# A change to a kernel

A Trainium2 kernel in raw Bass. Each change is traced through the code before it is run; then its result is given, and at the end why.

## The inputs

From the reference program:

~~~python
D_MODEL = 1024
BATCH = 1
SEQ = 256
DEPTH = 2
DEC_BATCH = 8
DEC_SEQ = 8
PAST_LEN = 1024
PAGE_SIZE = 128
N_A_LAYERS = DEPTH // 2
N_B_LAYERS = DEPTH - N_A_LAYERS
H_A = 8
DK_A = D_MODEL // (2 * H_A)
DV_A = D_MODEL // H_A
QK_W = H_A * DK_A
V_W = H_A * DV_A
IN_A_W = 2 * QK_W + 2 * V_W + 2 * H_A
CHUNK = 64
H_B = 8
HD_B = D_MODEL // H_B
QB_W = H_B * HD_B
BLOCK = 256
TOPK = 3
Q_BLOCK = 64
D_FF = 4 * D_MODEL
ALPHA = (2.0 * DEPTH) ** 0.25
BETA = (8.0 * DEPTH) ** -0.25
LN_EPS = 1e-5
F32 = jnp.float32
kernel_name = "yoco_mlstm_moba_decoder_step"
_drawn_inputs = setup_inputs
def setup_inputs(seed: int = 0) -> dict:
    key = jax.random.key(seed)
    ks = jax.random.split(key, 20)
    nrm = jax.random.normal
    n_pages = PAST_LEN // PAGE_SIZE
    n_used = DEC_BATCH * n_pages
    n_pool = (5 * n_used + 3) // 4
    page_table = jax.random.permutation(ks[0], n_pool)[:n_used].reshape(DEC_BATCH, n_pages).astype(jnp.int32)
    x_prompt = nrm(ks[1], (BATCH, SEQ, D_MODEL), F32)
    x_sample = nrm(ks[2], (DEC_BATCH, DEC_SEQ, D_MODEL), F32)
    state_C = 0.5 * nrm(ks[3], (N_A_LAYERS, DEC_BATCH, H_A, DK_A, DV_A), F32)
    state_n = nrm(ks[4], (N_A_LAYERS, DEC_BATCH, H_A, DK_A), F32)
    state_m = nrm(ks[5], (N_A_LAYERS, DEC_BATCH, H_A), F32)
    cache_k = nrm(ks[6], (n_pool, PAGE_SIZE, H_B, HD_B), F32)
    cache_v = nrm(ks[7], (n_pool, PAGE_SIZE, H_B, HD_B), F32)
    in_scale = jnp.concatenate([jnp.ones((2 * QK_W,), F32), jnp.full((V_W,), BETA, F32),
                                jnp.ones((V_W + 2 * H_A,), F32)]) * (D_MODEL ** -0.5)
    w_in_a = nrm(ks[8], (N_A_LAYERS, D_MODEL, IN_A_W), F32) * in_scale
    b_gate_a = jnp.concatenate([0.1 * nrm(ks[9], (N_A_LAYERS, H_A), F32),
                                3.0 + jax.random.uniform(ks[10], (N_A_LAYERS, H_A), F32, 0.0, 3.0)], axis=-1)
    w_out_a = nrm(ks[11], (N_A_LAYERS, V_W, D_MODEL), F32) * (V_W ** -0.5 * BETA)
    w_q_b = nrm(ks[12], (N_B_LAYERS, D_MODEL, QB_W), F32) * (D_MODEL ** -0.5)
    w_out_b = nrm(ks[13], (N_B_LAYERS, QB_W, D_MODEL), F32) * (QB_W ** -0.5 * BETA)
    kv_scale = jnp.concatenate([jnp.ones((QB_W,), F32), jnp.full((QB_W,), BETA, F32)]) * (D_MODEL ** -0.5)
    w_kv = nrm(ks[14], (D_MODEL, 2 * QB_W), F32) * kv_scale
    w_up = nrm(ks[15], (DEPTH, D_MODEL, D_FF), F32) * (D_MODEL ** -0.5)
    w_down = nrm(ks[16], (DEPTH, D_FF, D_MODEL), F32) * (D_FF ** -0.5 * BETA)
    ln_g = 1.0 + 0.02 * nrm(ks[17], (DEPTH, 2, D_MODEL), F32)
    ln_b = 0.02 * nrm(ks[18], (DEPTH, 2, D_MODEL), F32)
    return {"x_prompt": x_prompt, "x_sample": x_sample, "state_C": state_C, "state_n": state_n,
            "state_m": state_m, "cache_k": cache_k, "cache_v": cache_v, "page_table": page_table,
            "w_in_a": w_in_a, "b_gate_a": b_gate_a, "w_out_a": w_out_a, "w_q_b": w_q_b,
            "w_out_b": w_out_b, "w_kv": w_kv, "w_up": w_up, "w_down": w_down,
            "ln_g": ln_g, "ln_b": ln_b}
def setup_inputs(seed=0):
    import zlib
    import numpy as np
    out = dict(_drawn_inputs(seed))
    spreads = {}
    factors = {}
    for name, (base, spread) in spreads.items():
        noise = np.random.default_rng([zlib.crc32(name.encode()), seed]).standard_normal(out[name].shape)
        drawn = base * np.exp(spread * noise) if base else spread * noise
        out[name] = jnp.asarray(drawn.astype(out[name].dtype))
    for name, factor in factors.items():
        out[name] = (out[name] * factor).astype(out[name].dtype)
    return out
~~~

## The kernel

This version passes the check below. Parts that the changes do not touch are left out, as marked.

~~~python
import numpy as np
import concourse.bass as bass
from concourse import mybir
from contextlib import ExitStack
F32 = mybir.dt.float32
F32R = mybir.dt.float32r
I32 = mybir.dt.int32
ALU = mybir.AluOpType
ACT = mybir.ActivationFunctionType
AX = mybir.AxisListType
DM = 1024
# ... lines 12 to 22 stand in the diff
QSCALE = 128.0 ** -0.5
Q_QK, Q_V, Q_O, Q_WOA, Q_MLP0, Q_WK, Q_WV, Q_WQ, Q_WOB, Q_MLP1, N_QUADS = 0, 1, 2, 3, 4, 12, 13, 14, 15, 16, 24
UPS = [Q_MLP0 + 2 * g for g in range(4)] + [Q_MLP1 + 2 * g for g in range(4)]
ACT_QUADS = sorted([Q_QK, Q_V, Q_O, Q_WK, Q_WV, Q_WQ] + UPS)
NT = 8 * N_QUADS
RAW, SPL = 4, 4
SLOPES = [2.0 ** -(h + 1) for h in range(H)]
def constants():
    p = np.arange(128)
    ident = np.eye(128, dtype=np.float32)
# ... lines 33 to 56 left out
    slope = sl[4 * np.arange(2)[None, :] + j[:, None]]
# ... lines 58 to 67 left out
def bcast(ap, axis, n):
    v = ap.unsqueeze(axis)
    shape = list(v.shape)
    shape[axis] = n
# ... lines 72 to 74 left out
        self.eng, self.sem, self.n, self.shift = eng, sem, 0, 0
# ... lines 76 to 79 left out
def evac(t):
    q = t // 8
    mine = q in ACT_QUADS
    before = sum(1 for x in range(q) if (x in ACT_QUADS) == mine)
    return (0 if mine else 1), 8 * before + t % 8 + 1
def build(nc, x_prompt, x_sample, state_C, state_n, state_m, cache_k, cache_v, page_table,
# ... lines 86 to 89 left out
    with ctx:
        at = [nc.sbuf_base + (-nc.sbuf_base) % 64]
        top = nc.sbuf_usable_end
        def put(name, shape, dt=F32, where=at):
            size = 4 * int(np.prod(shape[1:]))
            t = nc.alloc_sbuf_tensor_at(name, shape, dt, offset=where[0])
            where[0] += size + (-size) % 32
            assert where[0] <= top, (name, where[0], top)
            return t
        raw2_at = at[0] + 2 * 8192
        raw = [put(f"raw{i}", [128, 8, 256]) for i in range(RAW)]
# ... lines 101 to 106 stand in the diff
        HH = put("h_hi", [128, NC8, T], F32R)
        HL = put("h_lo", [128, NC8, T], F32R)
        QA = put("q_attn", [128, H, T], F32, qk_at)
# ... lines 110 to 115 stand in the diff
        SQ = put("xx", [128, T])
        base = put("base", [128, 264])
        ident, ones, bmask = base[:, 0:128], base[:, 128:256], base[:, 256:264]
        lnT = put("ln_cols", [128, 64])
        bg = put("b_gate", [40, 1])
        table = put("page_table", [1, NB * PAGES], I32)
        phase_const = [at[0]]
        cat = put("attn_tables", [128, 384 + 1024 + 256 + 2 + 8])
        dist, keys, bias_own = cat[:, 0:384], cat[:, 384:1408], cat[:, 1408:1664]
        slope, nidx = cat[:, 1664:1666], cat[:, 1666:1674]
# ... lines 126 to 128 left out
        phase = at[0]
# ... lines 130 to 137 left out
        WGL = put("wg_lo", [128, 8, 128], F32R, ewk)
# ... lines 139 to 157 left out
        m0 = small[:, 0:8]
        ael = small[:, 8:16]
        mnew = small[:, 16:25]
        atr = put("a_rows", [8, TS], F32, a)
# ... lines 162 to 178 stand in the diff
        var = put("ln_var", [128, T], F32, ln_at)
# ... lines 180 to 200 stand in the diff
        def sem(name):
            return ctx.enter_context(nc.semaphore(name))
        s_raw = [sem(f"raw_loaded{i}") for i in range(RAW)]
        s_hi, s_lo, s_mm = sem("w_hi_split"), sem("w_lo_split"), sem("tile_done")
        s_ev = [sem("act_emptied"), sem("dve_emptied")]
        s_x, s_base, s_ml, s_gw, s_ln, s_n0, s_c0, s_at, s_tab = [
            sem(n) for n in ("x_in", "base_in", "mlstm_in", "gate_w_in", "ln_in", "n0_in", "c0_in", "attn_in", "table_in")]
        s_m0 = sem("m0_in")
        s_xt, s_xh, s_xl, s_xf = sem("x_turned"), sem("x_hi_done"), sem("x_lo_done"), sem("x_copied")
        s_lnt, s_lnc = sem("ln_turned"), sem("ln_copied")
        s_d, s_a, s_p = sem("dve_own"), sem("act_own"), sem("pool_own")
        s_gz, s_gh, s_gl, s_gp = sem("gate_zeroed"), sem("gate_hi"), sem("gate_lo"), sem("gate_done")
        s_gabs, s_gln, s_mt, s_emn, s_wsl, s_ws, s_al, s_aex = [
            sem(n) for n in ("gate_abs", "gate_log", "m_rows", "emn_rows", "ws_log", "ws_rows", "a_log", "a_rows_done")]
        s_colp, s_col = sem("cols_turned"), sem("cols_copied")
        s_bcp, s_bc = sem("pairs_cast"), sem("pairs_used")
        s_vt, s_vc = sem("v_turned"), sem("v_copied")
        s_sp, s_D, s_E, s_W = sem("mS_done"), sem("decay_log"), sem("decay_exp"), sem("weights_done")
        s_emp, s_emc, s_num, s_hg, s_hh, s_hl = [
            sem(n) for n in ("emn_cast", "emn_copied", "num_done", "gated", "h_hi_done", "h_lo_done")]
        s_kt, s_wk, s_km, s_cp, s_cadd, s_np, s_nadd = [
            sem(n) for n in ("k_tokens", "wsk_done", "wsk_masked_done", "c_product", "c_added", "n_product", "n_added")]
        s_cae = sem("c_decayed")
        s_sq = sem("relu_squared")
        s_st, s_lnp, s_var, s_rs, s_t, s_F, s_al2 = [
            sem(n) for n in ("sums_done", "stats_cast", "var_done", "rstd_guess", "centred", "ln_out", "x_scaled")]
        s_tp, s_tc, s_tv = sem("turn_done"), sem("turn_copied"), sem("v_turn_copied")
# ... lines 228 to 245 stand in the diff
        win = w_in_a[0]
        def wsrc(u):
            q, j = u // 4, u % 4
            c = 256 * j
            w, c0 = {Q_QK: (win, 0), Q_V: (win, 1024), Q_O: (win, 2048), Q_WOA: (w_out_a[0], 0),
                     Q_WK: (w_kv, 0), Q_WV: (w_kv, 1024), Q_WQ: (w_q_b[0], 0), Q_WOB: (w_out_b[0], 0)}[q]
            return lhs_k(w[:, c0 + c:c0 + c + 256])
        @block.sync
        def _(sp):
            def load_unit(u, src, more=0):
                if isinstance(more, int) and u < RAW:
                    pass
                else:
                    sp.wait_ge(s_lo, 2 * (u - RAW) + 2 + 2 * more)
                sp.dma_start(raw[u % RAW][:, :, :], src).then_inc(s_raw[u % RAW], 16)
            sp.dma_start(base[:, :], c_base).then_inc(s_base, 16)
            sp.dma_start(VT[:, 0:2, :], x_prompt[0].rearrange("(t p) c -> p t c", p=128)).then_inc(s_x, 16)
# ... lines 263 to 276 left out
            sp.dma_start(table[:, :], page_table.rearrange("b p -> (b p)").unsqueeze(0)).then_inc(s_tab, 16)
# ... lines 278 to 283 left out
            def mlp_loads(first, m):
                with sp.Fori(0, 4) as g:
                    for j in range(4):
                        load_unit(4 * first + j, lhs_k(w_up[m][:, bass.ds(g * 1024 + 256 * j, 256)]), 8 * g)
                    for j in range(4):
                        load_unit(4 * first + 4 + j,
                                  lhs_k(w_down[m][bass.ds(g * 1024, 1024), 256 * j:256 * j + 256]), 8 * g)
            mlp_loads(Q_MLP0, 0)
            for u in range(4 * Q_WK, 4 * Q_WK + 4):
                load_unit(u, wsrc(u))
# ... lines 294 to 330 stand in the diff
            mm = nc.tensor.matmul
            def dense(t, hi, lo, chunk_ready=None, turn=0, ev_shift=0, wait_ev=True):
                if wait_ev and t >= 2:
                    e, n = evac(t - 2)
                    pe.wait_ge(s_ev[e], n + ev_shift)
                pe.wait_ge(s_lo, t + 1 + 16 * turn)
                out = ps[t % 2][:, 0:T]
                for k in range(8):
                    if chunk_ready is not None:
# ... lines 340 to 342 left out
                    last = mm(out, WL[t % SPL][:, k, :], hi[:, k, :], start=False, stop=(k == 7))
                last.then_inc(s_mm, 1)
# ... lines 345 to 350 left out
            for n in range(8):
# ... lines 352 to 354 left out
                bank = ps[2 + n % 2]
# ... lines 356 to 361 left out
            for k in range(8):
# ... lines 363 to 365 left out
                last = mm(ps[5][:, 0:T], WGL[:, k, :], XH[:, k, :], start=False, stop=(k == 7))
# ... lines 367 to 370 left out
            for j in range(4):
                last = nc.tensor.transpose(ps[7][:, 352 + 8 * j:360 + 8 * j], n0[:, 128 * j:128 * j + 128],
# ... lines 373 to 380 left out
            for j in range(4):
                s = sel[:, (8 + j) * 128:(9 + j) * 128]
                mm(ps[7][:, 64 + 64 * j:128 + 64 * j], s, atr[:, :], start=True, stop=True)
                last = mm(ps[7][:, 320 + 8 * j:328 + 8 * j], s, ael, start=True, stop=True)
# ... lines 385 to 430 left out
            def state_step(i):
# ... lines 432 to 446 left out
                if 4 <= i < 8:
                    j = i - 4
                    pe.wait_ge(s_km, j + 1)
                    for half in range(2):
                        bank = ps[6 + half]
                        if j >= 1:
                            pe.wait_ge(s_cadd, 2 * j - 1 + half)
                        for bb in range(4):
                            b = 4 * half + bb
                            for h2 in range(2):
                                h = 2 * j + h2
                                last = mm(bank[64 * h2:64 * h2 + 64, 128 * bb:128 * bb + 128],
# ... lines 459 to 481 left out
            def kv_turn(i):
                n = i % 8
                if i < 8:
                    pe.wait_ge(s_ev[0], evac(8 * Q_WK + n)[1])
                    src = KA[:, n, :]
                else:
                    pe.wait_ge(s_ev[0], evac(8 * Q_WV + n)[1])
                    src = FR[n % 2]
# ... lines 490 to 513 left out
            def p_out(h):
                pe.wait_ge(s_pTc, h + 1)
                pe.wait_ge(s_tv, 8)
                if h >= 1:
                    pe.wait_ge(s_pA, h)
                c = slice(128 * h, 128 * h + 128)
                mm(ps[6][:, 0:256], VT[:, 0, c], PTt[h % 2][:, 0:256], start=True, stop=True)
                mm(ps[6][:, 128:256], VT[:, 1, c], PTt[h % 2][:, 256:384], start=False, stop=True,
                   skip_group_check=True).then_inc(s_pV, 1)
            def p_step(i):
                if 0 <= i - 2 < H:
                    p_out(i - 2)
                if 0 <= i - 1 < H:
                    p_turn(i - 1)
                if 0 <= i < H:
                    p_scores(i)
            for n in range(8):
                dense(8 * Q_WQ + n, XH, XL)
                if n == 0:
# ... lines 533 to 627 stand in the diff
            ln_stats(2)
            mlp(Q_MLP1, 32, 40)
            ln_stats(3)
            for n in range(8):
# ... lines 632 to 634 left out
                turn3(ps[4 + n % 2], X[:, n, :]).then_inc(s_tp, 1)
        @block.scalar
        def _(act):
# ... lines 638 to 738 left out
            def ln(l, last=False):
# ... lines 740 to 742 left out
                for n in range(8):
# ... lines 744 to 746 left out
                    src = LT[(n // 2) % 2][:, n % 2, :]
# ... lines 748 to 813 left out
            def p_copy(h):
# ... lines 815 to 817 left out
                A(PTt[h % 2][:, :], ps[3][:, 0:384], ACT.Copy).then_inc(s_pTc, 1)
            def p_step(i):
                if 0 <= i - 2 < H:
                    act.wait_ge(s_pV, i - 2 + 1)
                    A(AT[:, i - 2, :], ps[6][:, 0:256], ACT.Copy).then_inc(s_pA, 1)
                if 0 <= i - 1 < H:
                    p_copy(i - 1)
                if 0 <= i < H:
                    p_exp(i)
            for n in range(8):
                t = 8 * Q_WQ + n
                A(QA[:, n, :], tile(t), ACT.Copy, scale=QSCALE).then_inc(s_ev[0], 1)
                split(t + 4)
                p_step(n - 1)
                if n == 3:
# ... lines 833 to 884 stand in the diff
            ln(2)
            act.wait_ge(s_al2, 24)
            mlp_last(Q_MLP1)
            ln(3, True)
            ys = y_sample.rearrange("b t c -> (b t) c")
            for n in range(8):
                i = 16 + n
                act.wait_ge(s_tp, i + 1)
                act.wait_ge(s_to[n % 2], 32 * 4 + 32 * (n // 2))
                A(KO[n % 2][:, 0:2, :], ps[4 + n % 2][:, 0:256].rearrange("p (t c) -> p t c", t=2), ACT.Copy)
                A(KO[n % 2][0:64, 2, :], ps[4 + n % 2][0:64, 256:384], ACT.Copy).then_inc(s_tc, 1)
                act.wait_ge(s_tc, 8 + n + 1)
                act.dma_start(y_prompt[0, :, 128 * n:128 * n + 128].rearrange("(t p) d -> p t d", p=128),
                              KO[n % 2][:, 0:2, :]).then_inc(s_to[n % 2], 16)
                act.dma_start(ys[:, 128 * n:128 * n + 128], KO[n % 2][0:64, 2, :]).then_inc(s_to[n % 2], 16)
            for i in range(2):
                act.wait_ge(s_to[i], 32 * 8)
            act.wait_ge(s_out, 16 * outs[0])
        @block.vector
        def _(dve):
# ... lines 905 to 1024 left out
            def residual(t, turn=0, scale=None):
                n = t % 8
                dve.wait_ge(s_mm, t + 1 + 16 * turn)
                if scale is None:
                    ins = V.tensor_tensor(X[:, n, :], X[:, n, :], ps[t % 2][:, 0:T], ALU.add)
                else:
                    ins = V.scalar_tensor_tensor(X[:, n, :], X[:, n, :], scale, ps[t % 2][:, 0:T], ALU.mult, ALU.add)
# ... lines 1032 to 1120 left out
            def p_max(h):
# ... lines 1122 to 1127 left out
                V.tensor_reduce(st[:, 1:2], pl[:, 128:384], AX.X, ALU.max, negate=True).then_inc(s_pmx, 1)
            def p_norm(h):
# ... lines 1130 to 1132 left out
                V.tensor_scalar(pl[:, 0:128], pl[:, 0:128], st[:, 4:5], None, ALU.mult).then_inc(s_pnm, 1)
                V.tensor_scalar(pl[:, 128:384], pl[:, 128:384], st[:, 5:6], None, ALU.mult).then_inc(s_pnm, 1)
            def p_step(i):
                if 0 <= i < H:
                    p_max(i)
                if 0 <= i < H:
                    p_norm(i)
            for n in range(8):
                split(8 * Q_WQ + n + 3)
                if n == 0:
# ... lines 1143 to 1208 stand in the diff
                residual(8 * Q_WOB + n)
                split(8 * Q_WOB + n + 3)
            ln(2)
            with dve.Fori(0, 3) as g:
# ... lines 1213 to 1216 left out
        def _(pool):
            G = nc.gpsimd
            own = Own(pool, s_p)
            def sums(l, q, n):
                pool.wait_ge(s_ev[1], evac(8 * q + n)[1])
# ... lines 1222 to 1230 left out
            def scaled(l):
                for n in range(8):
                    pool.wait_ge(s_F, 8 * l + n + 1)
                    G.tensor_scalar(X[:, n, :], FR[n % 2][:, :], ALPHA, 1.0, ALU.mult, ALU.mult).then_inc(s_al2, 1)
            pool.wait_ge(s_num, H)
            for j in range(4):
                c = C0[:, j, :, :]
                G.tensor_tensor(c, c, bcast(aeP[:, j, :], 2, 128), ALU.mult).then_inc(s_cae, 1)
            def masked(j):
# ... lines 1240 to 1243 left out
                G.tensor_tensor(wsKm[:, :, :], bcast(wsK[0:64, 2, 128 * j:128 * j + 128], 1, NB),
                                bcast(bmask[0:64, :], 2, 128), ALU.mult).then_inc(s_km, 1)
            for n in range(8):
                sums(0, Q_WOA, n)
                if n >= 3 and n < 7:
                    masked(n - 3)
            scaled(0)
# ... lines 1251 to 1256 stand in the diff
            for n in range(8):
                sums(3, N_QUADS - 1, n)
INS = ["x_prompt", "x_sample", "state_C", "state_n", "state_m", "cache_k", "cache_v", "page_table", "w_in_a",
       "b_gate_a", "w_out_a", "w_q_b", "w_out_b", "w_kv", "w_up", "w_down", "ln_g", "ln_b"]
OUTS = [(1, TP, DM), (NB, LS, DM), (1, 1, H, DK, 128), (1, 1, H, DK), (1, 1, H), (1, TP, H, 128), (1, TP, H, 128),
        (1, NB, H, DK, 128), (1, NB, H, DK), (1, NB, H), (NB, LS, H, 128), (NB, LS, H, 128)]
def kernel(**inputs):
# ... lines 1264 to 1269 left out
    for name, a in named.items():
        arrays[f"in_{name}_dram"] = a
        args.append(nc.dram_tensor(f"in_{name}_dram", a.shape, mybir.dt.from_np(a.dtype), kind="ExternalInput").ap())
    for i, shape in enumerate(OUTS):
        args.append(nc.dram_tensor(f"out_{i}_dram", shape, F32, kind="ExternalOutput").ap())
# ... lines 1275 to 1277 left out
~~~

## The check

Each version is built for the chip and then run in the instruction-level simulator with its race detector on. The run must end, and the outputs must be finite and agree with the reference within bounds. A version can fail by a data race, a semaphore race, a deadlock, NaN or inf, wrong values, a read of memory that it has not written, or a refusal by the build. The simulator fills memory that was never written with NaN and refuses most reads of bytes that still belong to an earlier tile.

## Change 1, to the kernel above

~~~diff
--- before.py
+++ after.py
@@ -12,11 +12,13 @@
 NC8 = DM // 128
 TP, TS = 256, 64
 T = TP + TS
+RING = 12
 NB, LS = 8, 8
 H = 8
 DK = 64
 PAGES = 8
 PG = 128
+NPG = NB * PAGES
 BIG = 1.0e30
 ALPHA = 4.0 ** 0.25
 EPS = 1e-5
@@ -101,6 +103,7 @@
         WH = [put(f"w_hi{i}", [128, 8, 128], F32R) for i in range(SPL)]
         WL = [put(f"w_lo{i}", [128, 8, 128], F32R) for i in range(SPL)]
         X = put("x", [128, NC8, T])
+        xh_at = at[0]
         XH = put("x_hi", [128, NC8, T], F32R)
         XL = put("x_lo", [128, NC8, T], F32R)
         qk_at = [at[0]]
@@ -110,6 +113,7 @@
         KA = put("k_attn", [128, H, T], F32, qk_at)
         VT = put("v_tok", [128, 3, DM])
         FR = [put(f"fm{i}", [128, T]) for i in range(2)]
+        fs_at = at[0]
         FS = [put(f"sq{i}", [128, T]) for i in range(2)]
         A1 = put("sum_x", [128, T])
         A2 = put("sum_xx", [128, T])
@@ -162,17 +166,12 @@
         aeP = put("ae_pairs", [128, 4, NB], F32, a)
         nout = put("n_out", [8, 512], F32, a)
         b_ = [phase]
-        low = [phase]
-        b_[0] += 16384
-        raw_at = [raw2_at]
-        Kp = [put(f"k_page{i}", [128, DM], F32, raw_at) for i in range(4)]
+        KT = [put(f"k_turned{i}", [128, H, 256], F32, b_) for i in range(2)]
+        pt_at = [phase]
+        PT = [put(f"probs_turned{i}", [128, 16, 128], F32, pt_at) for i in range(2)]
         vreg = b_[0]
-        Vp = [put(f"v_page{i}", [128, DM], F32, b_) for i in range(4)]
-        pr = [vreg]
-        PL = [put(f"p_logit{i}", [128, 384], F32, pr) for i in range(2)]
-        PTt = [put(f"p_turned{i}", [128, 384], F32, pr) for i in range(2)]
-        pst = put("p_stats", [128, 8 * 8], F32, pr)
-        assert pr[0] <= b_[0]
+        raw_at, xhl_at = [raw2_at], [xh_at]
+        page = [put(f"page{i}", [128, DM], F32, w_) for i, w_ in enumerate([b_] * 4 + [raw_at] * 4 + [xhl_at] * 4)]
         ln_at = [vreg]
         LT = [put(f"ln_t{i}", [128, 2, T], F32, ln_at) for i in range(2)]
         mu = put("ln_mu", [128, T], F32, ln_at)
@@ -180,21 +179,24 @@
         rs = put("ln_rstd", [128, T], F32, ln_at)
         tmp = put("ln_tmp", [128, T], F32, ln_at)
         assert ln_at[0] <= b_[0]
-        b_[0] += 0
-        KT = [put(f"k_turned{i}", [128, H, 256], F32, low) for i in range(2)]
-        L = put("logits", [128, 2, PAGES * PG], F32, b_)
-        on_at = [b_[0] - 8192]
-        ON = put("o_rows", [128, 4, 2, 128], F32, on_at)
-        ko_at = [b_[0]]
-        PT = put("probs_turned", [128, 16, 128], F32, b_)
+        pr, on_at = [b_[0]], [b_[0]]
+        L = [put(f"logits{i}", [128, 2, PAGES * PG], F32, b_) for i in range(2)]
+        PL = [put(f"p_logit{i}", [128, 384], F32, pr) for i in range(2)]
+        PTt = [put(f"p_turned{i}", [128, 384], F32, pr) for i in range(2)]
+        pst = put("p_stats", [128, 8 * 8], F32, pr)
+        ON = []
+        for i in range(2):
+            on_at[0] = b_[0] - 8192 * (2 - i)
+            ON.append(put(f"o_rows{i}", [128, 4, 2, 128], F32, on_at))
+        ko_at = [b_[0] - 8192]
         KO = [put(f"turned{i}", [128, 3, 128], F32, ko_at) for i in range(2)]
-        QZ = put("q_padded", [128, H, 4, 32], F32, b_)
-        PO = put("own_probs", [128, 2, 64], F32, b_)
-        PTo = put("own_turned", [64, 2, 128], F32, b_)
-        sm = put("soft_small", [128, 64], F32, b_)
-        bsum, mxb, pen, nb = sm[:, 0:8], sm[:, 8:16], sm[:, 16:24], sm[:, 24:32]
-        omx, mn, ix, m2, nbo = sm[:, 32:34], sm[:, 34:36], sm[:, 36:38], sm[:, 38:40], sm[:, 40:42]
-        acc, den, rden = sm[:, 42:52], sm[:, 52:54], sm[:, 54:56]
+        free_at = [fs_at]
+        PTo = [put("own_turned1", [64, 2, 128], F32, free_at)]
+        free_at = [fs_at + 4 * T]
+        QZ = [put("q_padded0", [128, H, 4, 32], F32, b_), put("q_padded1", [128, H, 4, 32], F32, free_at)]
+        PTo.insert(0, put("own_turned0", [64, 2, 128], F32, b_))
+        PO = put("own_probs", [128, 2, 2, 64], F32, b_)
+        sm = put("soft_small", [128, 2, 56], F32, b_)
         AT = put("attn_prompt", [128, H, TP], F32, b_)
         AO = put("attn_sample", [128, H, TS], F32, b_)
         ps = [ctx.enter_context(nc.psum_tensor(f"ps{i}", [128, 512], F32)) for i in range(8)]
@@ -228,18 +230,24 @@
         s_to = [sem(f"turn_out{i}") for i in range(2)]
         s_pS, s_pmx, s_pex, s_pnm, s_pT, s_pTc, s_pV, s_pA = [
             sem(n) for n in ("pS_done", "p_max", "p_exp", "p_norm", "p_turn", "p_turn_copied", "p_out", "p_out_copied")]
-        s_k = [sem(f"k_in{i}") for i in range(4)]
-        s_v_ = [sem(f"v_in{i}") for i in range(4)]
-        s_qz, s_ktr, s_sc, s_own, s_Lr, s_sm, s_ex, s_rd = [
-            sem(n) for n in ("q_padded_done", "k_turned_page", "pair_scored", "own_scored", "scores_read", "softmax_bias",
-                             "exp_done", "rden_done")]
+        s_in = [sem(f"page_in{i}") for i in range(RING)]
+        s_used = sem("page_used")
+        s_qz, s_sc, s_own, s_ownr, s_Lr, s_sm, s_ex = [
+            sem(n) for n in ("q_padded_done", "pair_scored", "own_scored", "own_read", "scores_read", "softmax_bias",
+                             "exp_done")]
         s_qzz = sem("q_padded_zeroed")
-        s_kA, s_kD, s_ptt, s_ptc, s_pv, s_on, s_ot, s_ao = [
-            sem(n) for n in ("k_copied_act", "k_copied_dve", "probs_turned_n", "probs_copied", "page_summed",
+        s_kA, s_kD, s_ptt, s_ptc, s_xhp, s_on, s_ot, s_ao = [
+            sem(n) for n in ("k_copied_act", "k_copied_dve", "probs_turned_n", "probs_copied", "x_hi_prompt",
                              "o_scaled", "o_turned", "attn_out")]
         s_nm = sem("new_m")
         s_out = sem("stored")
         s_co, s_po = sem("c_stored"), sem("prompt_state_stored")
+        SCORE_BANK = (4, 7, 5, 6)
+        TURN_BANK = (2, 3, 0, 2)
+        def soft(G):
+            return sm[:, G, 0:8], sm[:, G, 8:10], sm[:, G, 10:20]
+        def page_banks(P):
+            return (2, 3) if P >= 6 and P % 2 else (0, 1)
         block = ctx.enter_context(nc.Block())
         def lhs_k(w):
             return w.rearrange("(k p) n -> p k n", p=128)
@@ -294,37 +302,41 @@
             sp.wait_ge(s_co, 16 * 8)
             sp.wait_ge(s_po, 16 * 4)
             sp.dma_start(cat[:, :], c_attn).then_inc(s_at, 16)
-            for u in range(4 * Q_WV, 4 * Q_WOB + 2):
+            def load_page(cache, g, slot, index):
+                number = sp.value_load(table[0:1, bass.ds(index, 1)] if not isinstance(index, int)
+                                       else table[0:1, index:index + 1], min_val=0, max_val=cache_k.shape[0] - 1)
+                if not isinstance(g, int) or g >= RING:
+                    sp.wait_ge(s_used, g - RING + 1)
+                sp.dma_start(page[slot][:, :], cache[bass.ds(number, 1)].rearrange("a t h d -> (a t) (h d)"))\
+                    .then_inc(s_in[slot], 16)
+            def pages(first, last):
+                g = first
+                while g < last:
+                    cache, off = (cache_k, 0) if g < NPG else (cache_v, NPG)
+                    end = min(last, NPG if g < NPG else 2 * NPG)
+                    rounds = (end - g) // RING
+                    if g % RING == 0 and rounds >= 2:
+                        with sp.Fori(g // RING, g // RING + rounds) as i:
+                            for p in range(RING):
+                                load_page(cache, RING * i + p, p, RING * i + p - off)
+                        g += RING * rounds
+                    else:
+                        load_page(cache, g, g % RING, g - off)
+                        g += 1
+            for u in range(4 * Q_WV, 4 * Q_WV + 4):
                 load_unit(u, wsrc(u))
-            def load_page(cache, dst, loaded, index, freed=None):
-                page = sp.value_load(table[0:1, bass.ds(index, 1)] if not isinstance(index, int)
-                                     else table[0:1, index:index + 1], min_val=0, max_val=cache_k.shape[0] - 1)
-                if freed is not None:
-                    sp.wait_ge(*freed)
-                sp.dma_start(dst[:, :], cache[bass.ds(page, 1)].rearrange("a t h d -> (a t) (h d)"))\
-                    .then_inc(loaded, 16)
-            def k_pages(first, last):
-                with sp.Fori(first // 4, last // 4) as i:
-                    for p in range(4):
-                        load_page(cache_k, Kp[p], s_k[p], 4 * i + p, (s_ktr, 4 * i + p - 3))
-            def v_pages(first, last):
-                with sp.Fori(first // 4, last // 4) as i:
-                    for p in range(4):
-                        load_page(cache_v, Vp[p], s_v_[p], 4 * i + p, (s_pv, 4 * i + p - 3))
             sp.wait_ge(s_tab, 16)
+            sp.wait_ge(s_al2, 16)
+            pages(0, 4)
+            for u in range(4 * Q_WQ, 4 * Q_WOB + 2):
+                load_unit(u, wsrc(u))
             sp.wait_ge(s_lo, 8 * Q_WOB)
-            for p in range(4):
-                load_page(cache_k, Kp[p], s_k[p], p)
-            sp.wait_ge(s_pA, H)
-            for p in range(4):
-                load_page(cache_v, Vp[p], s_v_[p], p)
-            k_pages(4, 36)
-            v_pages(4, 36)
-            k_pages(36, 64)
+            pages(4, 8)
+            sp.wait_ge(s_mm, 8 * Q_WQ + 8)
+            pages(8, 2 * NPG)
             for u in range(4 * Q_WOB + 2, 4 * Q_WOB + 4):
-                sp.wait_ge(s_ktr, 64)
+                sp.wait_ge(s_used, 2 * NPG)
                 load_unit(u, wsrc(u))
-            v_pages(36, 64)
             mlp_loads(Q_MLP1, 1)
         @block.tensor
         def _(pe):
@@ -533,95 +545,115 @@
                     kv_turn(15)
                 p_step(n - 1)
             pe.wait_ge(s_ev[0], evac(8 * Q_WQ + 7)[1])
-            for i in range(7, 10):
-                p_step(i)
-            pe.wait_ge(s_pA, H)
             def turn_page(P):
-                pe.wait_ge(s_k[P % 4], 16 * (P // 4 + 1))
-                if P >= 2:
-                    pe.wait_ge(s_kA, P - 1)
-                    pe.wait_ge(s_kD, P - 1)
+                pe.wait_ge(s_in[P % RING], 16 * (P // RING + 1))
+                left = P if P <= 6 else P - 1
+                if P >= 1:
+                    pe.wait_ge(s_kA, left)
+                    pe.wait_ge(s_kD, left)
+                if P == 7:
+                    pe.wait_ge(s_pmx, H)
                 for h in range(H):
-                    last = nc.tensor.transpose(ps[2 * (P % 2) + h // 4][:, 128 * (h % 4):128 * (h % 4) + 128],
-                                               Kp[P % 4][:, 128 * h:128 * h + 128], ident)
-                last.then_inc(s_ktr, 1)
+                    last = nc.tensor.transpose(ps[page_banks(P)[h // 4]][:, 128 * (h % 4):128 * (h % 4) + 128],
+                                               page[P % RING][:, 128 * h:128 * h + 128], ident)
+                last.then_inc(s_used, 1)
+            def own_scores():
+                pe.wait_ge(s_tv, 8)
+                for G in range(2):
+                    for a_ in range(2):
+                        for j in range(4):
+                            h, c = 4 * a_ + j, 128 * G + 64 * a_
+                            last = mm(ps[7][32 * j:32 * j + 32, c:c + 64],
+                                      QA[:, h, TP + 32 * G:TP + 32 * G + 32], KA[:, h, TP:T], start=True, stop=True,
+                                      skip_group_check=True)
+                last.then_inc(s_own, 1)
             def score_pair(pair):
                 G, bb, r = pair // 16, pair // 4 % 4, pair % 4
                 pe.wait_ge(s_kA, 2 * pair + 2)
                 pe.wait_ge(s_kD, 2 * pair + 2)
+                if pair % 16 == 0:
+                    pe.wait_ge(s_qz, G + 1)
+                if pair == 2:
+                    pe.wait_ge(s_ownr, 1)
+                    pe.wait_ge(s_pA, H)
+                if pair in (16, 18):
+                    pe.wait_ge(s_Lr, 2 + pair - 16)
                 for a_ in range(2):
                     for j in range(4):
-                        last = mm(ps[4 + 2 * a_ + r // 2][32 * j:32 * j + 32, 256 * (r % 2):256 * (r % 2) + 256],
-                                  QZ[:, 4 * a_ + j, bb, :], KT[pair % 2][:, 4 * a_ + j, :],
+                        last = mm(ps[SCORE_BANK[2 * a_ + r // 2]][32 * j:32 * j + 32,
+                                                                  256 * (r % 2):256 * (r % 2) + 256],
+                                  QZ[G][:, 4 * a_ + j, bb, :], KT[pair % 2][:, 4 * a_ + j, :],
                                   start=(bb == 0 and r % 2 == 0), stop=True, skip_group_check=True)
                 last.then_inc(s_sc, 1)
             def probs_turn(G):
-                pe.wait_ge(s_kA, 32 * G + 32)
-                for a_ in range(2):
-                    for j in range(4):
-                        h = 4 * a_ + j
-                        last = mm(ps[0][32 * j:32 * j + 32, 64 * a_:64 * a_ + 64],
-                                  QA[:, h, TP + 32 * G:TP + 32 * G + 32], KA[:, h, TP:T], start=True, stop=True,
-                                  skip_group_check=True)
-                last.then_inc(s_own, 1)
+                pe.wait_ge(s_kA, NPG)
+                pe.wait_ge(s_kD, NPG)
                 pe.wait_ge(s_ex, 10 * G + 2)
                 for a_ in range(2):
-                    last = nc.tensor.transpose(ps[1][0:64, 128 * a_:128 * a_ + 128], PO[:, a_, :], ident)
+                    last = nc.tensor.transpose(ps[1][0:64, 128 * a_:128 * a_ + 128], PO[:, G, a_, :], ident)
                 last.then_inc(s_ptt, 1)
                 for c in range(4):
                     for i in range(4):
                         m = 4 * c + i
                         pe.wait_ge(s_ex, 10 * G + 2 + m // 2 + 1)
-                        if c >= 2 and i == 0:
-                            pe.wait_ge(s_ptc, 5 * G + c)
-                        last = nc.tensor.transpose(ps[4 + c % 2][:, 128 * i:128 * i + 128],
-                                                   L[:, m // 8, 128 * (m % 8):128 * (m % 8) + 128], ident)
+                        if c == 3 and i == 0:
+                            pe.wait_ge(s_ptc, 5 * G + 2)
+                        last = nc.tensor.transpose(ps[TURN_BANK[c]][:, 128 * i:128 * i + 128],
+                                                   L[G][:, m // 8, 128 * (m % 8):128 * (m % 8) + 128], ident)
                     last.then_inc(s_ptt, 1)
-            def values(G):
-                def o(bb, a_, j):
-                    c = 256 * (bb % 2) + 128 * a_
-                    return ps[6 + bb // 2][32 * j:32 * j + 32, c:c + 128]
+            def o_bank(G, bb):
+                return ps[4 + 2 * G + bb // 2]
+            def own_values(G):
                 pe.wait_ge(s_ptc, 5 * G + 1)
+                pe.wait_ge(s_Lr, 6 if G == 0 else 8)
                 for bb in range(4):
                     for a_ in range(2):
                         for j in range(4):
-                            h = 4 * a_ + j
-                            mm(o(bb, a_, j), PTo[:, a_, 32 * j:32 * j + 32], VT[0:64, 2, 128 * h:128 * h + 128],
+                            h, c = 4 * a_ + j, 256 * (bb % 2) + 128 * a_
+                            mm(o_bank(G, bb)[32 * j:32 * j + 32, c:c + 128],
+                               PTo[G][:, a_, 32 * j:32 * j + 32], VT[0:64, 2, 128 * h:128 * h + 128],
                                start=(bb % 2 == 0 and a_ == 0), stop=True, skip_group_check=True)
                 pe.wait_ge(s_ptc, 5 * G + 5)
-                for bb in range(4):
-                    for p in range(PAGES):
-                        P = 32 * G + 8 * bb + p
-                        pe.wait_ge(s_v_[P % 4], 16 * (P // 4 + 1))
-                        for a_ in range(2):
-                            for j in range(4):
-                                h = 4 * a_ + j
-                                last = mm(o(bb, a_, j), PT[:, 8 * a_ + p, 32 * j:32 * j + 32],
-                                          Vp[P % 4][:, 128 * h:128 * h + 128], start=False, stop=True,
-                                          skip_group_check=True)
-                        last.then_inc(s_pv, 1)
+            def page_values(G, bb):
+                for p in range(PAGES):
+                    g = NPG + 32 * G + 8 * bb + p
+                    pe.wait_ge(s_in[g % RING], 16 * (g // RING + 1))
+                    for a_ in range(2):
+                        for j in range(4):
+                            h, c = 4 * a_ + j, 256 * (bb % 2) + 128 * a_
+                            last = mm(o_bank(G, bb)[32 * j:32 * j + 32, c:c + 128],
+                                      PT[G][:, 8 * a_ + p, 32 * j:32 * j + 32],
+                                      page[g % RING][:, 128 * h:128 * h + 128], start=False, stop=True,
+                                      skip_group_check=True)
+                    last.then_inc(s_used, 1)
             def out_turn(G):
                 pe.wait_ge(s_on, G + 1)
                 for bb in range(4):
                     for a_ in range(2):
-                        last = nc.tensor.transpose(
-                            ps[6 + bb // 2][:, 256 * (bb % 2) + 128 * a_:256 * (bb % 2) + 128 * a_ + 128],
-                            ON[:, bb, a_, :], ident)
+                        c = 256 * (bb % 2) + 128 * a_
+                        last = nc.tensor.transpose(o_bank(G, bb)[:, c:c + 128], ON[G][:, bb, a_, :], ident)
                 last.then_inc(s_ot, 1)
+            p_step(7)
+            own_scores()
+            turn_page(0)
+            turn_page(1)
+            p_step(8)
+            turn_page(2)
+            turn_page(3)
+            score_pair(0)
+            p_step(9)
+            for pair in range(2, NPG // 2):
+                turn_page(2 * pair)
+                turn_page(2 * pair + 1)
+                score_pair(pair - 1)
+            score_pair(NPG // 2 - 1)
             for G in range(2):
-                for pair in range(16 * G, 16 * G + 16):
-                    turn_page(2 * pair)
-                    turn_page(2 * pair + 1)
-                    if pair == 16:
+                probs_turn(G)
+                own_values(G)
+                for bb in range(4):
+                    page_values(G, bb)
+                    if G == 1 and bb == 0:
                         out_turn(0)
-                        pe.wait_ge(s_ao, 1)
-                    if pair % 16 == 1:
-                        pe.wait_ge(s_qz, G + 1)
-                    if pair % 16 >= 1:
-                        score_pair(pair - 1)
-                score_pair(16 * G + 15)
-                probs_turn(G)
-                values(G)
             out_turn(1)
             for n in range(8):
                 dense(8 * Q_WOB + n, XH, XL, (lambda k: (s_xl, 24 + k + 1)) if n == 0 else None)
@@ -833,52 +865,73 @@
                     act.wait_ge(s_tv, 8)
                     store(p_v[0].rearrange("(t p) h d -> p t (h d)", p=128), VT[:, 0:2, :])
                     store(s_v_d.rearrange("b t h d -> (b t) (h d)"), VT[0:64, 2, :])
-            for i in range(7, 10):
-                p_step(i)
             def q_lay(G):
-                if G == 0:
-                    act.wait_ge(s_qzz, 1)
-                else:
-                    act.wait_ge(s_sc, 16 * G)
+                act.wait_ge(s_qzz, G + 1)
+                act.wait_ge(s_ev[0], evac(8 * Q_WQ + 7)[1])
                 for bb in range(4):
-                    ins = A(QZ[:, :, bb, 8 * bb:8 * bb + 8],
+                    ins = A(QZ[G][:, :, bb, 8 * bb:8 * bb + 8],
                             QA[:, :, TP + 32 * G + 8 * bb:TP + 32 * G + 8 * bb + 8], ACT.Copy)
                 ins.then_inc(s_qz, 1)
             def k_copy(P):
-                act.wait_ge(s_ktr, P + 1)
+                act.wait_ge(s_used, P + 1)
                 if P >= 4:
                     act.wait_ge(s_sc, P // 2 - 1)
                 A(KT[P // 2 % 2][:, 0:4, 128 * (P % 2):128 * (P % 2) + 128],
-                  ps[2 * (P % 2)][:, :].rearrange("p (h t) -> p h t", h=4), ACT.Copy).then_inc(s_kA, 1)
-            def exps(G):
-                act.wait_ge(s_sm, G + 1)
-                for a_ in range(2):
-                    A(PO[:, a_, :], PO[:, a_, :], ACT.Exp, bias=nbo[:, a_:a_ + 1],
-                      accum_out=acc[:, 5 * a_ + 4:5 * a_ + 5]).then_inc(s_ex, 1)
-                for m in range(8):
+                  ps[page_banks(P)[0]][:, :].rearrange("p (h t) -> p h t", h=4), ACT.Copy).then_inc(s_kA, 1)
+            def exp_step(G, i):
+                nb, nbo, acc = soft(G)
+                if i == 0:
+                    act.wait_ge(s_sm, G + 1)
+                if i < 2:
+                    A(PO[:, G, i, :], PO[:, G, i, :], ACT.Exp, bias=nbo[:, i:i + 1],
+                      accum_out=acc[:, 5 * i + 4:5 * i + 5]).then_inc(s_ex, 1)
+                else:
+                    m = i - 2
                     a_, n = m // 4, m % 4
-                    c = L[:, a_, 256 * n:256 * n + 256]
+                    c = L[G][:, a_, 256 * n:256 * n + 256]
                     A(c, c, ACT.Exp, bias=nb[:, m:m + 1], accum_out=acc[:, 5 * a_ + n:5 * a_ + n + 1])\
                         .then_inc(s_ex, 1)
+            def probs_copy(G):
+                act.wait_ge(s_ptt, 5 * G + 1)
+                A(PTo[G][:, :, :], ps[1][0:64, 0:256].rearrange("p (a r) -> p a r", a=2), ACT.Copy).then_inc(s_ptc, 1)
+                for c in range(4):
+                    act.wait_ge(s_ptt, 5 * G + c + 2)
+                    A(PT[G][:, 4 * c:4 * c + 4, :], ps[TURN_BANK[c]][:, :].rearrange("p (m r) -> p m r", m=4),
+                      ACT.Copy).then_inc(s_ptc, 1)
             def out_copy(G):
                 act.wait_ge(s_ot, G + 1)
                 for bb in range(4):
                     b = 4 * G + bb
-                    src = ps[6 + bb // 2][:, 256 * (bb % 2):256 * (bb % 2) + 256]\
+                    src = ps[4 + 2 * G + bb // 2][:, 256 * (bb % 2):256 * (bb % 2) + 256]\
                         .rearrange("p (h r) -> p h r", h=8)[:, :, 8 * bb:8 * bb + 8]
                     ins = A(AO[:, :, 8 * b:8 * b + 8], src, ACT.Copy)
                 ins.then_inc(s_ao, 1)
-            for G in range(2):
-                q_lay(G)
-                for P in range(32 * G, 32 * G + 32):
-                    k_copy(P)
-                    if P == 33:
-                        out_copy(0)
-                exps(G)
+            q_lay(0)
+            p_step(7)
+            k_copy(0)
+            k_copy(1)
+            p_step(8)
+            k_copy(2)
+            k_copy(3)
+            p_step(9)
+            k_copy(4)
+            k_copy(5)
+            q_lay(1)
+            for P in range(6, NPG):
+                k_copy(P)
+                if 41 <= P < 51:
+                    exp_step(0, P - 41)
+            probs_copy(0)
+            for i in range(10):
+                exp_step(1, i)
+            probs_copy(1)
+            out_copy(0)
+            act.wait_ge(s_used, 2 * NPG - 8)
+            for n in range(8):
+                A(XH[:, n, 0:TP], AT[:, n, :], ACT.Copy).then_inc(s_xhp, 1)
             out_copy(1)
             act.wait_ge(s_ao, 2)
             for n in range(8):
-                A(XH[:, n, 0:TP], AT[:, n, :], ACT.Copy)
                 A(XH[:, n, TP:T], AO[:, n, :], ACT.Copy).then_inc(s_xh, 1)
             for n in range(8):
                 split(8 * Q_WOB + n + 4)
@@ -1143,66 +1196,94 @@
                     dve.wait_ge(s_tp, 16)
                     v_copy(7, s_tv, ps[5])
                 p_step(n - 1)
-            for i in range(7, 10):
-                p_step(i)
-            V.memset(QZ[:, :, :, :], 0.0).then_inc(s_qzz, 1)
+            p_step(7)
             def k_copy(P):
-                dve.wait_ge(s_ktr, P + 1)
+                dve.wait_ge(s_used, P + 1)
                 if P >= 4:
                     dve.wait_ge(s_sc, P // 2 - 1)
                 V.tensor_copy(KT[P // 2 % 2][:, 4:8, 128 * (P % 2):128 * (P % 2) + 128],
-                              ps[2 * (P % 2) + 1][:, :].rearrange("p (h t) -> p h t", h=4)).then_inc(s_kD, 1)
-            def softmax(G):
-                dve.wait_ge(s_sc, 16 * G + 16)
-                for c in range(4):
-                    V.tensor_reduce(bsum[:, 2 * c:2 * c + 2], ps[4 + c][:, :].rearrange("p (n k) -> p n k", n=2),
-                                    AX.X, ALU.add)
-                    V.scalar_tensor_tensor(L[:, c // 2, 512 * (c % 2):512 * (c % 2) + 512],
-                                           keys[:, 512 * (c % 2):512 * (c % 2) + 512], slope[:, c // 2:c // 2 + 1],
-                                           ps[4 + c][:, :], ALU.mult, ALU.add)
-                dve.wait_ge(s_own, G + 1)
-                own(V.tensor_tensor(PO[:, :, :].rearrange("p a k -> p (a k)"), ps[0][:, 0:128],
-                                    bias_own[:, 128 * G:128 * G + 128], ALU.add))
+                              ps[page_banks(P)[1]][:, :].rearrange("p (h t) -> p h t", h=4)).then_inc(s_kD, 1)
+            def parts(G):
+                s = sm[:, G, :]
+                return s[:, 22:30], s[:, 30:38], s[:, 38:46], s[:, 46:48], s[:, 48:50], s[:, 50:52], s[:, 52:54]
+            def logits(G, c):
+                bsum = parts(G)[0]
+                bank = ps[SCORE_BANK[c]]
+                V.tensor_reduce(bsum[:, 2 * c:2 * c + 2], bank[:, :].rearrange("p (n k) -> p n k", n=2),
+                                AX.X, ALU.add)
+                V.scalar_tensor_tensor(L[G][:, c // 2, 512 * (c % 2):512 * (c % 2) + 512],
+                                       keys[:, 512 * (c % 2):512 * (c % 2) + 512], slope[:, c // 2:c // 2 + 1],
+                                       bank[:, :], ALU.mult, ALU.add).then_inc(s_Lr, 1)
+            def block_max(G):
+                _, mxb, _, omx, _, _, _ = parts(G)
+                dve.wait_ge(s_Lr, 4 * G + 4)
+                V.tensor_reduce(mxb, L[G][:, :, :].rearrange("p a (n k) -> p (a n) k", n=4), AX.X, ALU.max)
+                own(V.tensor_reduce(omx, PO[:, G, :, :], AX.X, ALU.max))
+            def left_out(G):
+                bsum, _, pen, _, mn, ix, _ = parts(G)
                 an_ = "p (a n) -> p a n"
-                V.tensor_reduce(mxb, L[:, :, :].rearrange("p a (n k) -> p (a n) k", n=4), AX.X, ALU.max)
-                V.tensor_reduce(omx, PO[:, :, :], AX.X, ALU.max)
                 own(V.tensor_reduce(mn, bsum.rearrange(an_, a=2), AX.X, ALU.min))
                 own(V.tensor_tensor(pen.rearrange(an_, a=2), bsum.rearrange(an_, a=2), bcast(mn, 2, 4), ALU.is_le))
                 own(V.tensor_tensor(pen, pen, nidx, ALU.mult))
                 own(V.tensor_reduce(ix, pen.rearrange(an_, a=2), AX.X, ALU.max))
                 own(V.tensor_tensor(pen.rearrange(an_, a=2), nidx.rearrange(an_, a=2), bcast(ix, 2, 4), ALU.is_equal))
                 own(V.tensor_scalar(pen, pen, -BIG, None, ALU.mult))
+            def biases(G):
+                _, mxb, pen, omx, _, _, m2 = parts(G)
+                nb, nbo, _ = soft(G)
+                an_ = "p (a n) -> p a n"
                 own(V.tensor_tensor(mxb, mxb, pen, ALU.add))
                 own(V.tensor_reduce(m2, mxb.rearrange(an_, a=2), AX.X, ALU.max))
                 own(V.tensor_tensor(m2, m2, omx, ALU.max))
                 V.tensor_scalar(nbo, m2, -1.0, None, ALU.mult)
                 V.tensor_tensor(nb.rearrange(an_, a=2), pen.rearrange(an_, a=2), bcast(m2, 2, 4), ALU.subtract)\
                     .then_inc(s_sm, 1)
-                if G == 0:
-                    for i in range(2):
-                        dve.wait_ge(s_to[i], 32 * 4)
-                dve.wait_ge(s_ptt, 5 * G + 1)
-                V.tensor_copy(PTo[:, :, :], ps[1][0:64, 0:256].rearrange("p (a r) -> p a r", a=2)).then_inc(s_ptc, 1)
-                for c in range(4):
-                    dve.wait_ge(s_ptt, 5 * G + c + 2)
-                    V.tensor_copy(PT[:, 4 * c:4 * c + 4, :], ps[4 + c % 2][:, :].rearrange("p (m r) -> p m r", m=4))\
-                        .then_inc(s_ptc, 1)
-                own(V.tensor_reduce(den, acc.rearrange("p (a n) -> p a n", a=2), AX.X, ALU.add))
+            def scale_out(G):
+                den, rden = sm[:, G, 20:22], sm[:, G, 54:56]
+                dve.wait_ge(s_ex, 10 * G + 10)
+                own(V.tensor_reduce(den, soft(G)[2].rearrange("p (a n) -> p a n", a=2), AX.X, ALU.add))
                 own(V.reciprocal(rden, den))
-                dve.wait_ge(s_pv, 32 * G + 32)
+                dve.wait_ge(s_used, NPG + 32 * G + 32)
                 for c in range(4):
                     bb, a_ = 2 * (c // 2), c % 2
-                    ins = V.tensor_scalar(ON[:, bb:bb + 2, a_, :],
-                                          ps[6 + c // 2][:, :].rearrange("p (b a d) -> p b a d", b=2, a=2)[:, :, a_, :],
+                    ins = V.tensor_scalar(ON[G][:, bb:bb + 2, a_, :],
+                                          ps[4 + 2 * G + c // 2][:, :]
+                                          .rearrange("p (b a d) -> p b a d", b=2, a=2)[:, :, a_, :],
                                           rden[:, a_:a_ + 1], None, ALU.mult)
                 ins.then_inc(s_on, 1)
-            for G in range(2):
-                for P in range(32 * G, 32 * G + 32):
-                    k_copy(P)
-                softmax(G)
+            dve.wait_ge(s_own, 1)
+            V.tensor_tensor(PO[:, :, :, :].rearrange("p g a k -> p (g a k)"), ps[7][:, 0:256], bias_own, ALU.add)\
+                .then_inc(s_ownr, 1)
+            dve.wait_ge(s_ownr, 1)
+            for P in range(NPG):
+                k_copy(P)
+                if P == 33:
+                    dve.wait_ge(s_sc, 16)
+                    logits(0, 0)
+                    logits(0, 2)
+                elif P == 35:
+                    logits(0, 1)
+                    logits(0, 3)
+                elif P == 37:
+                    block_max(0)
+                elif P == 39:
+                    left_out(0)
+                    biases(0)
+            for i in range(2):
+                dve.wait_ge(s_to[i], 32 * 4)
+            dve.wait_ge(s_sc, 32)
+            for c in (0, 2, 1, 3):
+                logits(1, c)
+            block_max(1)
+            left_out(1)
+            biases(1)
+            scale_out(0)
+            for n in range(8):
+                dve.wait_ge(s_xhp, n + 1)
+                V.tensor_tensor(XL[:, n, 0:TP], AT[:, n, :], XH[:, n, 0:TP].bitcast(F32), ALU.subtract)
+            scale_out(1)
             for n in range(8):
                 dve.wait_ge(s_xh, 8 * 3 + n + 1)
-                V.tensor_tensor(XL[:, n, 0:TP], AT[:, n, :], XH[:, n, 0:TP].bitcast(F32), ALU.subtract)
                 V.tensor_tensor(XL[:, n, TP:T], AO[:, n, :], XH[:, n, TP:T].bitcast(F32), ALU.subtract)\
                     .then_inc(s_xl, 1)
             for n in range(8):
@@ -1251,6 +1332,8 @@
             for n in range(8):
                 sums(1, Q_WK - 1, n)
             scaled(1)
+            for G2 in range(2):
+                G.memset(QZ[G2][:, :, :, :], 0.0).then_inc(s_qzz, 1)
             for n in range(8):
                 sums(2, Q_WOB, n)
             scaled(2)
~~~

### Trace

1. Hunks in order.
 - Constants: `RING = 12`, `NPG = 64`.
 - Layout: `xh_at`, `fs_at`; KT at phase, PT[0..1] over KT; 12 `page` slots (0-3 after KT, 4-7 at raw2, 8-11 at XH); two L; PL/PTt/pst and ON[0] on L[0]; ON[1] and KO on L[1]; PTo[1] and QZ[1] on FS; doubled PO and `sm`.
 - Semaphores: `s_in` x12, `s_used`, `s_ownr`, `s_xhp`; `s_ktr`, `s_pv`, `s_k`, `s_v_`, `s_rd` go. Bank maps follow.
 - Sync: one ring of 128 pages.
 - Tensor: prompt steps mixed with page turns, own scores into ps[7], values in banks 4-7.
 - Scalar, Vector: matching copies, softmax, XH/XL writes.
 - Pool: the two QZ memsets.

2. Bytes. KT is 2x8192; PT is 2x8192 on the same span. Slots 0-3 add 16384, L 16384, QZ[0] 4096, PTo[0] 1024, PO 1024, sm 448, AT+AO 10240: 65984 in all. The old chain was 65280, so growth is 704 bytes; the fixed part is left out. LN temporaries need 10240 of slots 0-3. PL+PTt+pst is 6400, under 8192. QZ[1] covers fs_at+1280 to +5376; FS, A1, A2 and SQ reach +6400, so `base` is untouched. PTo[1] takes 1024 of FS0's 1280. In `sm`, acc is 10:20, den 20:22, bsum 22:30, on to m2 52:54 and rden 54:56: no overlap.

3. Ring arithmetic. `pages(8, 128)`: singles 8-11; at 12, rounds = 52//12 = 4, so Fori(1,5) covers 12-59; singles 60-63 and 64-71; at 72, rounds = 4, Fori(6,10) covers 72-119; singles 120-127. V indices subtract 64. Load g waits `s_used >= g-11`, which is page g-12 consumed. The reader waits 16*(g//12+1); page 127 sits in slot 7 and waits 176, its eleventh load. Only one load per slot is in flight, which meets the Trainium skill's DMA rule that shared completion counts must not mix.

4. First loads against old owners. Slots 0-3 wait `s_al2 >= 16`: Pool counts after ln(1)'s last `s_F`, so LT, mu and rstd are spent. Could that wait starve WQ loads into a cycle? ln(1) precedes WK's matmuls and needs no WQ unit. Slots 4-7 wait `s_lo` 120, every tile through WQ split, so raw2 and raw3 are free. Slots 8-11 wait `s_mm` 120, PE's last XH/XL read for WQ. All three starts are guarded.

5. PE, ACT and DVE at the start. PE: p_step(7), own_scores, turn 0, turn 1 (waits kA, kD >= 1). DVE: p_step(7), `s_own`, PO, then copies. ACT: q_lay(0), p_step(7), copies 0-1, p_step(8). PE's p_out(6) needs `s_pTc` 7 and `s_pA` 6, both from ACT's p_step(7). score_pair(0) needs `s_qz` 1, early on ACT. p_out(7) needs `s_pTc` 8 and `s_pA` 7 from p_step(8). k_copy(4) needs `s_sc` 1, issued before p_step(9). Turn 6 needs six copies; copies 4 and 5 also need only `s_sc` 1. No cycle.

6. Banks for pages. P=0 uses 0/1 after `evac(8 * Q_WQ + 7)`. P=1 to 6 wait for every earlier page. P=7 uses 2/3 after `s_pmx` 8, and p_out(7) already waited for PTt's copy out of ps[3]. P=8 waits for 7 copies, releasing page 6 in 0/1; P=9 waits for 8, releasing page 7. ACT reads the first bank, DVE the second. Which bank p_scores writes is left out; the `s_pmx` wait fits ps[2].

7. Score banks. Pair 0 takes 4 and 5, whose token turns are drained by `s_tv` 8. Pair 2 takes 7 and 6: `s_ownr` releases own scores, `s_pA` 8 releases ps[6]. Pair 16 waits `s_Lr` 2, and logits (0,0),(0,2) read banks 4 and 5; pair 18 waits 4, covering 7 and 6. At P=33 DVE waits `s_sc` 16, issued on PE after turns 32 and 33, whose copies only need earlier scores. Turn 35 needs 34 copies, done by then. This closes.

8. L overlays. logits(0) overwrites PL/PTt after `s_sc` 16, later in PE order than p_out(7); the skill says matmuls complete in order. L[1] waits `s_to` 128 for KO's stores. ON[0] over L[0] waits `s_used` 96 and `s_ex` 10; ON[1] waits 128. PT over KT: ACT waits `s_ptt`, after PE saw kA and kD 64 and finished scores.

9. Turned probabilities. Banks are 2, 3, 0, 2; the second use waits `s_ptc` 5G+2, after ACT copied chunk 0. Group 1 starts after `s_ptc` 5. own_values(0) overwrites 4/5 after `s_Lr` 6, which logits(1) reaches with c=0 and c=2; group 1 waits 8. out_turn(0) writes 4/5 after `s_on` 1, DVE's reads done. DVE has finished biases(1) by then, so exp_step(1) on ACT is not held up.

10. XH/XL against slots 8-11. ACT waits `s_used` 120; the last page there is 119. DVE's XL write waits `s_xhp`. WOB units 2 and 3 wait 128, releasing slots 4-7. scale_out(0) precedes the XL work, and out_copy(0) precedes the XH work, so no wait crosses.

11. Pool memsets. They run after scaled(1), so readers of A1/A2 have finished; sums(2) rewrites A1, A2 and SQ only after WOB residuals, behind PE's last read. QZ[0] is now cleared without DVE's path behind `s_at` (which follows `s_co` and `s_po`). Does a store from an mLSTM buffer still read those bytes at phase+49152? The tenants and the earlier waits on stores are left out; the stores belong to the layer before all of MLP0. Nothing printed shows an overlap.

12. Operands. Pool touches SBUF only; `PO` addition has one PSUM input; PSUM writes are fp32. The builder's treatment of the added `value_load` calls cannot be read here.

13. Forecast: a pass is expected. The riskiest printed access is writing XH over ring slots 8-11, closed by `act.wait_ge(s_used, 2 * NPG - 8)`. The residual doubt is the early QZ[0] clear, which would appear as a data race.

Verdict before the run: it passes the check (chance of passing: 74 in 100).

### Result

The version passed the check.

## Why change 1 passed

A near version failed with a data race:

~~~text
RaceCondition: Single-core race (core 0)
READ(q_attn_66) without proper synchronization with prior op WRITE(q_attn_66) which is Activation instruction #398, but this READ is only synchronized with Activation instructions through #397.
Prior Instruction I-7315 : ACT Activation wait:S[tile_done]>=120 out=[dt.float32@q_attn_66_set+2240:[[2560, 128], [1, 320]]] in=[dt.float32@ps1_set:[[512, 128], [1, 320]], 0, 0.08838834764831845, 0] func=ActivationFunctionType.Copy  update:S[act_emptied]++1
[cut]
~~~

From that version to this one:

~~~diff
--- before.py
+++ after.py
@@ -868,4 +868,5 @@
             def q_lay(G):
                 act.wait_ge(s_qzz, G + 1)
+                act.wait_ge(s_ev[0], evac(8 * Q_WQ + 7)[1])
                 for bb in range(4):
                     ins = A(QZ[G][:, :, bb, 8 * bb:8 * bb + 8],
~~~

The easiest place to break was `q_lay(0)` on the Scalar queue. The change moves it ahead of `p_step(7)`, straight after the loop that writes `QA`, and it reads `QA[:, :, ...]`, so all eight heads. Head 7 is written by that loop's last `QA` copy, on the same engine.

In the old kernel `q_lay(0)` came after `p_step(9)` and waited on `s_qzz` from Vector, behind prompt steps that need Tensor work issued after `pe.wait_ge(s_ev[0], evac(8 * Q_WQ + 7)[1])`. Now `s_qzz` comes from Pool's memsets, which do not depend on `QA`. The line that keeps it right is `act.wait_ge(s_ev[0], evac(8 * Q_WQ + 7)[1])`, a wait for 80.

The near version differs by that line alone. Its message names Activation #398, offset 2240 = 7 x 320, so `QA[:, 7, :]`, and says the read is ordered only through #397. The reading instruction is not named; it is likely the first copy of `q_lay(0)`. The rule, that queue order alone does not order a same-engine read after a write, comes from the message together with the repair, since the message does not name the reader's engine; the Trainium skill's VectorE page measures such stale reads, one with a ScalarE accumulator. The chip was not run.

The trace in hindsight. The forecast was right, but step 5 left the deciding hazard unexamined: it lists "q_lay(0)" first on ACT and follows waits for deadlock only, without naming the ones inside `q_lay`. It never asks whether ACT's own write of `QA[:, 7, :]` is complete, and step 13 ranks the XH overwrite as riskiest instead.

The recounts agree: 65984 and 704 bytes, Fori(1,5) and Fori(6,10), 176 for page 127, `s_used` 120.

Step 6 on the bank of `p_scores`, and step 11 on stores under `QZ[0]`, rested on left-out lines. The pass settles both doubts for the simulator's race detector, and step 12's, on the added `value_load` calls, for the builder.

To carry over. When a change moves a read earlier on the engine that wrote the data, or hands the flag it waits on to another engine, check that some remaining wait still covers the last write's completion; queue position is not enough.
